# A change to a kernel

A Trainium2 kernel in Tile. Each change is traced through the code before it is run; then its result is given, and at the end why.

## The inputs

From the reference program:

~~~python
D_MODEL = 1024
BATCH = 1
SEQ = 512
DEPTH = 2
GRID_W = 64
CTX_LEN = 256
N_MIXERS = 2
FF_HIDDEN = 2816
RW_HEAD = 64
RW_HEADS = D_MODEL // RW_HEAD
DECAY_LORA = 64
AAA_LORA = 64
GATE_LORA = 160
HY_N_FILT = 2
HY_BANDS = 16
HY_EMB = 2 * HY_BANDS + 1
HY_HID = 64
HY_FAST_DECAY = 0.3
HY_SLOW_DECAY = 1.5
HY_TARGET = 1e-2
NORM_EPS = 1e-6
GN_EPS = 64e-5
N_RWKV = (DEPTH + N_MIXERS - 1) // N_MIXERS
N_HYENA = DEPTH // N_MIXERS
kernel_name = 'hybrid_rwkv7_hyena_diffusion_block'
F32 = jnp.float32
_first_inputs = setup_inputs
~~~

The reference program's inputs, by name, type and shape:

~~~text
x: float32 [1, 512, 1024]
c: float32 [1, 1024]
ctx: float32 [1, 256, 1024]
c_ctx: float32 [1024]
mod_w: float32 [2, 1024, 9216]
mod_b: float32 [2, 9216]
norm_g: float32 [2, 3, 1024]
ffn_w_gu: float32 [2, 2, 1024, 5632]
ffn_w_down: float32 [2, 2, 2816, 1024]
rw_mix: float32 [1, 6, 1024]
rw_w_rkv: float32 [1, 3, 1024, 1024]
rw_w_o: float32 [1, 1024, 1024]
rw_w0: float32 [1, 2, 1024]
rw_w1: float32 [1, 2, 1024, 64]
rw_w2: float32 [1, 2, 64, 1024]
rw_a0: float32 [1, 2, 1024]
rw_a1: float32 [1, 2, 1024, 64]
rw_a2: float32 [1, 2, 64, 1024]
rw_g1: float32 [1, 1024, 160]
rw_g2: float32 [1, 160, 1024]
rw_k_k: float32 [1, 1024]
rw_k_a: float32 [1, 1024]
rw_r_k: float32 [1, 16, 64]
rw_ln_g: float32 [1, 1024]
rw_ln_b: float32 [1, 1024]
hy_w_in: float32 [1, 1024, 3072]
hy_conv_w: float32 [1, 3, 3072]
hy_conv_b: float32 [1, 3072]
hy_f_w1: float32 [1, 33, 64]
hy_f_b1: float32 [1, 64]
hy_f_freq: float32 [1, 2, 64]
hy_f_w2: float32 [1, 64, 64]
hy_f_b2: float32 [1, 64]
hy_f_w3: float32 [1, 64, 2048]
hy_deltas: float32 [1, 2, 1024]
hy_bias: float32 [1, 2, 1024]
hy_w_out: float32 [1, 1024, 1024]
final_g: float32 [1024]
~~~

## The kernel

This version passes the check below. Parts that the changes do not touch are left out, as marked.

~~~python
import math
from contextlib import ExitStack
import numpy as np
import concourse.bass as bass
import concourse.tile as tile
from concourse import mybir
F32 = mybir.dt.float32
F32R = mybir.dt.float32r
I32 = mybir.dt.int32
AF = mybir.ActivationFunctionType
ALU = mybir.AluOpType
AX = mybir.AxisListType
PSUM = bass.MemoryType.PSUM
DRAM = bass.MemoryType.DRAM
P = 128
# ... lines 16 to 19 left out
TL = 512
# ... lines 21 to 27 left out
LA = 11
LDA = 1
SVB = 5
KLB = 2
ET = mybir.EngineType
MS = {ET.PE, ET.DVE}
NPREP = 1.3
MXP = 2
MK = {ET.DVE, ET.Activation}
MKN = (2, 2, 2, 2, 0, 3, 3, 2)
MKO = 5
KW = 5
PQ = 3
WPOOL = True
PB = 2
BF16 = mybir.dt.bfloat16
NVEC = 2
NL = 0
ML = {ET.PE, ET.DVE, ET.Pool}
NZ = 4
NLD = 2
FIRST = {"AG", "KK", "Bc", "L", "Dl"}
NBG = (1, 1, 2)
READY = {39: (4, 5), 43: (3, 6), 47: (7,)}
ZB = 8
THIRD = (2, 3, 6, 7, 9, 10, 12, 13)
HFS = 2
HSK = 3
NI = ((3, 3, 3), (2, 2, 3), (3, 3, 3), (3, 3, 3))
IO, UQ, O1, O2 = 6, 3, 1, 0
NC = TA // 64
LAT = (0, TL, "l")
CTX = (TL, TC, "c")
HALVES = [(0, TL // 2, "l"), (TL // 2, TL // 2, "l")]
_PV = (
    ["c", "cctx"]
    + [f"modb{i}{k}" for i in range(2) for k in range(9)]
    + [f"ng{i}{s}" for i in range(2) for s in range(3)]
    + ["fg"]
    + [f"mix{j}" for j in range(6)]
    + ["w00", "w01", "a00", "a01", "k_k", "k_a", "r_k", "ln_g", "ln_b"]
    + [f"cw{j}{q}" for j in range(3) for q in range(3)]
    + [f"cb{q}" for q in range(3)]
    + ["hb0", "hb1"]
)
PVI = {n: i * DT for i, n in enumerate(_PV)}
NPV = len(_PV) * DT
def pv_vectors(I):
    v = {"c": I["c"][0], "cctx": I["c_ctx"], "fg": I["final_g"]}
    for i in range(2):
        for k in range(9):
            v[f"modb{i}{k}"] = I["mod_b"][i, k * D : (k + 1) * D]
        for s in range(3):
            v[f"ng{i}{s}"] = I["norm_g"][i, s]
    for j in range(6):
        v[f"mix{j}"] = I["rw_mix"][0, j]
    for d in range(2):
        v[f"w0{d}"] = I["rw_w0"][0, d]
        v[f"a0{d}"] = I["rw_a0"][0, d]
        v[f"hb{d}"] = I["hy_bias"][0, d]
    for n in ("k_k", "k_a", "ln_g", "ln_b"):
        v[n] = I["rw_" + n][0]
    v["r_k"] = I["rw_r_k"][0].reshape(-1)
    for q in range(3):
        for j in range(3):
            v[f"cw{j}{q}"] = I["hy_conv_w"][0, j, q * D : (q + 1) * D]
        v[f"cb{q}"] = I["hy_conv_b"][0, q * D : (q + 1) * D]
    return v
CST = {}
def shape_constants():
    r = np.arange(P)
    parts = {}
    parts["ident"] = np.eye(P)
    parts["bo64"] = (r[:, None] // 64 == r[None] // 64) / 64.0
    sel = np.zeros((P, DT, 16))
    for m in range(DT):
        sel[r, m, 2 * m + r // 64] = 1.0
    parts["sel16"] = sel.reshape(P, P)
    sc = np.ones((P, 6, 65))
    sc[:, :, 0] = 0.0
# ... lines 108 to 114 stand in the diff
        CST[n] = (o, a.shape[1])
        o += a.shape[1]
    CST["all"] = (0, o)
    cst = np.concatenate([a.astype(np.float32) for a in parts.values()], axis=1)
    selT = np.zeros((48, DT, P), np.float32)
    for m in range(DT):
        for o in (0, 32):
            selT[o + 2 * m + r // 64, m, r] = 1.0
    return cst, selT.reshape(48, D)
shape_constants()
def hyena_constants():
    L = TL
    t = np.linspace(0.0, 1.0, L, dtype=np.float32)
    band = np.linspace(1e-4, 15, 16, dtype=np.float32)
    ang = (np.float32(2 * math.pi / L) * np.arange(L, dtype=np.float32)[:, None] * band[None]).astype(np.float32)
    z = np.concatenate([t[:, None], np.cos(ang), -np.sin(ang)], axis=1).astype(np.float32)
    negt = -t.reshape(4, P).T
    n = np.arange(256)
    f = np.arange(257)[:, None]
    cm, sm = np.cos(2 * np.pi * f * n / 512), -np.sin(2 * np.pi * f * n / 512)
    fd = np.concatenate([cm[:256], cm[256:257], sm[1:256]])
    w = np.where(f[:256] == 0, 1.0, 2.0) / 512
    idi = w * sm[:256]
    idi[0] = np.cos(np.pi * n) / 512
    idf = np.concatenate([w * cm[:256], idi])
    return z.T, negt, fd.T.astype(np.float32), idf.astype(np.float32)
def host_arrays(I):
    I = {k: np.asarray(v) for k, v in I.items()}
    A = {}
    A["xT"] = I["x"][0].T
    A["ctxT"] = I["ctx"][0].T
    v = pv_vectors(I)
    A["pv"] = np.concatenate([v[n].reshape(DT, P).T for n in _PV], axis=1)
    A["mod_w"] = I["mod_w"]
    A["wgu"] = I["ffn_w_gu"].reshape(4, D, 2 * F)
    A["wd"] = I["ffn_w_down"].reshape(4, F, D)
    A["wrkv"] = I["rw_w_rkv"][0]
    A["wo"] = I["rw_w_o"][0]
    A["lng"] = I["rw_ln_g"]
    A["w1"] = np.concatenate([I["rw_w1"][0, 0], I["rw_w1"][0, 1]], axis=1)
    A["a1"] = np.concatenate([I["rw_a1"][0, 0], I["rw_a1"][0, 1]], axis=1)
    wa2 = np.concatenate([I["rw_w2"][0], I["rw_a2"][0]]).reshape(4, 64, DT, P).transpose(2, 1, 0, 3)
    A["wa2"] = np.concatenate([wa2, wa2], axis=1)
    A["g1"] = I["rw_g1"][0]
    A["g2"] = I["rw_g2"][0]
    A["win"] = I["hy_w_in"][0]
    A["wout"] = I["hy_w_out"][0]
    A["fw1"] = I["hy_f_w1"][0]
    A["fw2"] = I["hy_f_w2"][0]
    A["fw3"] = I["hy_f_w3"][0]
    A["fsm"] = np.stack(
        [I["hy_f_b1"][0], I["hy_f_freq"][0, 0], I["hy_f_b2"][0], I["hy_f_freq"][0, 1]], axis=1
    )
    A["delt"] = I["hy_deltas"][0].reshape(1, 2 * D)
    A["cst"], A["selT"] = shape_constants()
    A["selq"] = np.concatenate([A["selT"][4 * q : 4 * q + 32, q * 256 : q * 256 + 256] for q in range(4)])
    A["zT"], A["negt"], A["fdt"], A["idf"] = hyena_constants()
    A = {k: np.ascontiguousarray(a) for k, a in A.items()}
    for a in A.values():
        assert a.dtype == np.float32
    return A
class Norm:
    def __init__(self, K, X, i, s, segs):
        self.K, self.X, self.i, self.s, self.segs = K, X, i, s, segs
        self.acc, self.y, self.pb = ([None] * len(segs) for _ in range(3))
    def tile(self, tag, shape, h, bufs=1):
        return self.K.gnp.tile(shape, F32, tag=f"{tag}{h}", name=self.K.nm(tag), bufs=bufs)
    def sq(self, h, m):
        nc = self.K.nc
        o, w, _ = self.segs[h]
        src = self.X[m][:, o : o + w]
        if self.acc[h] is None:
            self.acc[h] = self.tile("nacc", [P, w], h)[:, :w]
            nc.scalar.activation(self.acc[h], src, AF.Square)
        else:
            q = self.tile("nsq", [P, max(w for _, w, _ in self.segs)], "", 2)[:, :w]
            nc.scalar.activation(q, src, AF.Square)
            nc.vector.tensor_add(self.acc[h], self.acc[h], q)
    def stat(self, h):
        if self.y[h] is not None:
# ... lines 195 to 204 left out
    def bcast(self, h):
# ... lines 206 to 210 left out
        for j in range(w // P):
            nc.tensor.matmul(
                pt[:, j * P : (j + 1) * P], self.y[h][:, j : j + 1].to_broadcast([P, P]), self.K.ident, start=True, stop=True
            )
        self.pb[h] = self.tile("nacc", [P, w], h)[:, :w]
        nc.scalar.copy(self.pb[h], pt)
# ... lines 217 to 235 left out
class K:
    def __init__(self, tc, A, ctx):
# ... lines 238 to 242 left out
        self.dram = ctx.enter_context(tc.tile_pool(name="scratch", bufs=1, space=DRAM))
# ... lines 244 to 257 left out
    def nm(self, s):
        self.uid += 1
        return f"{s}_{self.uid}"
# ... lines 261 to 314 left out
    def mod_pe(self, i, k, whos=("l", "c")):
# ... lines 316 to 326 left out
        for n in range(2):
            nc.scalar.copy(row[:, n * 512 : (n + 1) * 512], acc[n][:2, :])
# ... lines 329 to 333 left out
    def mod_dve(self, i, k, whos):
        nc = self.nc
        accs = [self.modp.tile([P, D], F32, tag=f"macc{w}", name=self.nm("macc")) for w in whos]
        for q in range(DT):
            raw = self.mod_raw(i, k, q)
            for w, acc in zip(whos, accs):
                sc = self.cs[:, q, (0 if w == "l" else 1)].unsqueeze(1)
# ... lines 341 to 401 left out
    def split(self, hi, lo, src, pool=False):
        self.nc.scalar.copy(hi, src)
# ... lines 404 to 418 left out
    def tail(self, n, xh, xl, post, nxt, later=None, mid=None):
        W = {}
        def mul(m, h):
            o, w, _ = nxt.segs[h]
            wh, wl = W[m // 2]
            c = slice((m % 2) * P, (m % 2 + 1) * P)
# ... lines 425 to 479 left out
    def ffn(self, X, segs, i, s, f, parts, nrm, nxt, first=None):
        nc, tc = self.nc, self.tc
        W = sum(w for _, w, _ in segs)
        with ExitStack() as cx:
# ... lines 484 to 515 left out
            for n in parts:
                dh, dl = [], []
                for jp in range(j0, j0 + n, 2):
# ... lines 519 to 523 left out
                    cs = [slice(jj * P, (jj + 1) * P) for jj in range(2)]
# ... lines 525 to 547 left out
                for mp in range(0, DT, 2):
                    wh, wl = self.wload()
                    for m in (mp, mp + 1):
                        c = slice((m % 2) * P, (m % 2 + 1) * P)
# ... lines 552 to 560 left out
    def scratch(self, name, shape):
        return self.dram.tile(shape, F32, tag=name, name=name)
# ... lines 563 to 570 left out
        nm = lambda n, x: n + "".join(map(str, x))
        self.S_A = {x: self.scratch(nm("S_A", x), [6, P, NP, 2, 64]) for x in gd}
        self.S_K = {x: self.scratch(nm("S_K", x), [6, P, NP, 2, 64]) for x in gd}
    def head_rows(self, pool, tag, ri, n, nt, pad):
# ... lines 575 to 578 left out
        for o in (0, 32):
            nc.scalar.copy(pad[:, :, o : o + n], ri)
        for j0 in range(0, nt, 4):
# ... lines 582 to 585 left out
            c = slice(j0 * P, (j0 + k) * P)
            nc.scalar.copy(out[:, c], pt[:48])
            nc.vector.tensor_sub(out[32:48, c], pt[32:48], out[32:48, c].bitcast(F32))
        return out
    def rwkv_proj(self, X, nrm, xclose):
# ... lines 591 to 594 left out
        with ExitStack() as cx:
# ... lines 596 to 602 left out
            nc.scalar.copy(self.selT, raw)
# ... lines 604 to 616 left out
            def mix_part(t, j, m, lat, ctx):
                mc = slice(m, m + 1)
# ... lines 619 to 657 left out
            def prod(ncols, xh, xl, segs, first=None):
                for c0 in range(0, ncols, 256):
                    cn = min(256, ncols - c0)
                    wh, wl = self.wload()
                    ccs = [slice(c1, min(c1 + P, cn)) for c1 in range(0, cn, P)]
# ... lines 663 to 677 left out
            def first(wh, wl, ccs):
# ... lines 679 to 681 left out
                for q, (o, w, _) in enumerate(both):
                    c = slice(o, o + w)
# ... lines 684 to 688 left out
                    lo = lambda m: nc.vector.tensor_tensor(
                        xl[m][:, c], ts[m][:, c], xh[m][:, c].bitcast(F32), ALU.subtract
                    )
                    stages = [
# ... lines 693 to 695 left out
                        lambda m: nc.scalar.copy(xh[m][:, c], ts[m][:, c]),
# ... lines 697 to 718 left out
            def lora(xs, func, stack):
# ... lines 720 to 730 left out
                for d in range(2):
                    h_, o_ = slice(d * 64, d * 64 + 64), slice(64 - d * 64, P - d * 64)
                    nc.scalar.copy(stack[d][h_], t[h_])
                    nc.gpsimd.tensor_tensor(lo[h_], t[h_], stack[d][h_].bitcast(F32), ALU.subtract)
                    nc.sync.dma_start(t2[o_], lo[h_])
                    nc.scalar.copy(stack[d][o_], t2[o_])
# ... lines 737 to 789 left out
            for m, pts in prod(D, xh, xl, both):
# ... lines 791 to 800 left out
                nc.scalar.copy(vt[:, :TL], p0)
                nc.scalar.copy(vt[:, TL:], p1[:, :TC])
# ... lines 803 to 819 left out
    def rwkv_prep(self, bp):
        nc = self.nc
        cE = 0.5 * math.exp(-0.5)
        W = TA // 2
# ... lines 824 to 828 left out
        def T(tag, w=W, bufs=2):
            return bp.tile([P, W], F32, tag=tag, name=self.nm(tag), bufs=bufs)[:, :w]
        def lora2(m):
# ... lines 832 to 835 left out
            nc.scalar.copy(hi, raw)
# ... lines 837 to 839 left out
        def front(s):
            m, half = s["m"], s["half"]
            mc = slice(m, m + 1)
# ... lines 843 to 845 left out
            k, r = T("k"), T("r", wl)
# ... lines 847 to 852 left out
            kk = s["kk"] = T("kk")
# ... lines 854 to 857 left out
            for d in range(2):
                q = bp.tile([P, nch, 65], F32, tag=f"q{d}", name=self.nm("q"))
                a = T(f"a{d}")
                nc.gpsimd.memset(q[:, :, 0:1], 0.0)
                rows = slice(d * 64, d * 64 + 64)
# ... lines 863 to 874 left out
        def middle(s):
# ... lines 876 to 878 left out
            mc = slice(m, m + 1)
# ... lines 880 to 882 left out
            for d in range(2):
                q, a = s["q"][d], s["a"][d]
                ka, kd = T("ka", W, 1), a
# ... lines 886 to 895 left out
                nc.scalar.copy(self.PC[:, m, d, c0 : c0 + nch].unsqueeze(2), Em[:, :, 64:65])
# ... lines 897 to 904 left out
                rb = T("rb", wl, 1) if d == 0 else r
# ... lines 906 to 909 left out
                for hh in range(2):
                    h_ = slice(hh * 64, hh * 64 + 64)
# ... lines 912 to 923 left out
        def back(s):
# ... lines 925 to 933 left out
            nc.scalar.copy(v, pt)
# ... lines 935 to 949 left out
    def rwkv_scan(self, cx, po):
        nc = self.nc
        pools = [self.pool(n, 1, cx) for n in ("sfirst", "schk")]
        hr = [slice(0, 64), slice(64, P)]
        ysum = po.tile([P, DT, TL], F32, tag="ysum", name="ysum")
        selg = po.tile([P, 256], F32, tag="selg", name="selg")
        def T(shape, tag, bufs=1):
            return pools[tag not in FIRST].tile(shape, F32, tag=tag, name=self.nm(tag), bufs=bufs)
        def flat(ap):
            n = len(ap.shape)
            if n == 3:
                return ap.rearrange("p a b -> p (a b)")
            return ap.rearrange("p a b c -> p (a b c)")
# ... lines 963 to 970 left out
        def load(i):
# ... lines 972 to 975 left out
            c = slice(ch % 6, ch % 6 + 2)
            AG = T([P, 2, 2, NP, 2, 64], "AG", RING)
            KK = T([P, 2, NP, 2, 64], "KK", 2)
            if NLD <= i < RING:
                nc.gpsimd.memset(AG[:, :, :, 0, 0, 0:1], 0.0)
            for hh in range(2):
                z = AG[hr[1 - hh], :, hh].rearrange("p c a s t -> p c (a s t)")
                if i < NZ:
                    nc.scalar.activation(z, self.ones[hr[1 - hh]].unsqueeze(2).to_broadcast([64, 2, NP * P]), AF.Copy, scale=0.0)
                else:
                    nc.gpsimd.memset(z, 0.0)
                nc.sync.dma_start(
                    AG[hr[hh], :, hh].rearrange("p c a s t -> p c (a s t)"),
                    self.S_A[x][c, hr[hh]].rearrange("c p a s t -> p c (a s t)"),
                )
            nc.sync.dma_start(
                KK.rearrange("p c a s t -> p c (a s t)"), self.S_K[x][c].rearrange("c p a s t -> p c (a s t)")
            )
            t.setdefault("ld", {})[g] = (ch, AG, KK)
        def load_v(t, g, ci):
            v = t.setdefault("v", {})[g, ci] = T([P, 2, NP, 64], "SV", SVB)
            for hh in range(2):
                nc.sync.dma_start(
                    v[hr[1 - hh], hh].rearrange("p a v -> p (a v)"),
                    self.S_V[g][t["chs"][ci], hh].rearrange("s a v -> s (a v)"),
                )
        def load_k(t, g, ci):
            ch = t["chs"][ci]
            k = t.setdefault("k", {})[g, ci] = T([P, NP, 2, 64], "KL", KLB)
            nc.sync.dma_start(
                k.rearrange("p a s t -> p (a s t)"),
                self.S_K[g, t["d"], ch // 6][ch % 6].rearrange("p a s t -> p (a s t)"),
            )
        def keys(t, g, ci):
            k = t["k"][g, ci]
            kt = self.ps()
            for p_ in range(NP):
                nc.tensor.transpose(kt[:, p_ * P : (p_ + 1) * P], k[:, p_].rearrange("p s t -> p (s t)"), self.ident)
            KT = t.setdefault("KT", {})[g, ci] = T([P, NP, 2, 64], "KT", 2)
            nc.scalar.copy(flat(KT), kt)
        ev = []
        def evacs(n):
            for _ in range(n):
                if ev:
                    ev.pop(0)()
        def causal(dst, src, d, ns, base):
            nc.scalar.copy(dst, src)
            nc.gpsimd.affine_select(
                out=dst, in_=dst, compare_op=ALU.is_ge, fill=0.0, base=base,
                pattern=[[0, NP], [1, ns], [1 if d == 0 else -1, 64]], channel_multiplier=-1 if d == 0 else 1,
            )
        def stage_a(t, g, ci, lead):
            d = t["d"]
            ch = t["chs"][ci]
            ch0, AG, KK = t["ld"][g]
            c = ch - ch0
            u = 2 * g + ci
            ns = 2 if ch < 8 else 1
            if u == 0:
                t["Bc"] = T([P, 4, NP, 64], "Bc", 3)
                t["ops"] = {}
            Bc = t["Bc"]
            Hu = T([P, NP, 64], "Hu", RKT) if ns == 2 else None
            if lead and count[0] % 3:
                sc = self.ps().rearrange("p (a h s t) -> p a h s t", a=NP, h=2, s=1)
            else:
                sc = self.psc.tile([P, NP, 2, 2, 64], F32, tag="sc", name=self.nm("sc"))
            for p_ in range(NP):
                nc.tensor.matmul(
                    sc[:, p_, :, :ns, :], KK[:, c, p_].rearrange("p s t -> p (s t)"), AG[:, c, :, p_, :ns, :],
                    start=True, stop=True,
                )
            t["ops"][g, ci] = (AG[:, c], Hu)
            def evac(hh):
                h_, o_ = hr[hh], hr[1 - hh]
                nc.scalar.copy(Bc[h_, u], sc[h_, :, hh, 0, :])
                causal(AG[o_, c, hh, :, :ns], sc[o_, :, hh, :ns, :], d, ns, -1)
                if ns == 2:
                    causal(Hu[h_].unsqueeze(2), sc[h_, :, hh, 1:2, :], d, 1, 0)
            for hh in range(2):
# ... lines 1056 to 1077 stand in the diff
            Lf = L.rearrange("p a r -> p (a r)")
            o = 1 if d == 0 else 32
            piv = bass.AP(Lf.tensor, Lf.offset + o, [list(Lf.ap[0]), [66, 16]])
            T1f = T1.rearrange("p a r -> p (a r)")
            z = bass.AP(T1f.tensor, T1f.offset + 1 - d, [list(T1f.ap[0]), [34, 16]])
            nc.vector.tensor_tensor(T1, L2[:, :, 1 - d], piv.unsqueeze(2).to_broadcast([P, 16, 32]), ALU.mult)
            nc.vector.memset(z, 0.0)
            yield
            nc.vector.tensor_tensor(L2[:, :, d], L2[:, :, d], T1, ALU.subtract)
            yield
            for q in range(0, 32, 2) if d == 0 else range(31, 0, -2):
                q2 = q + 1 if d == 0 else q - 1
                r1 = slice(q + 1, 32) if d == 0 else slice(0, q)
                r2 = slice(q + 2, 32) if d == 0 else slice(0, q - 1)
                js = slice(0, q // 2 + 1) if d == 0 else slice(q // 2, 16)
                n, w1, w2 = js.stop - js.start, r1.stop - r1.start, r2.stop - r2.start
                for tm, p, rs, w in ((T2, q2, r2, w2), (T1, q, r1, w1)):
                    if w:
                        nc.vector.tensor_tensor(
                            tm[:, js, rs], L[:, p, rs].unsqueeze(1).to_broadcast([P, n, w]),
                            Dl[:, js, p : p + 1].to_broadcast([P, n, w]), ALU.mult,
                        )
                yield
                for tm, rs, w in ((T2, r2, w2), (T1, r1, w1)):
                    if w:
                        nc.vector.tensor_tensor(Dl[:, js, rs], Dl[:, js, rs], tm[:, js, rs], ALU.subtract)
                yield
        def halves(d):
            lo, hi = (0, 1) if d == 0 else (1, 0)
            lrs = [slice(hh * 64 + lo * 32, hh * 64 + lo * 32 + 32) for hh in range(2)]
            hrs = [slice(hh * 64 + hi * 32, hh * 64 + hi * 32 + 32) for hh in range(2)]
# ... lines 1109 to 1134 stand in the diff
            t["NX"] = Dlo = T([P, 16, 32], "Dlo", 1)
            for hh in range(2):
                nc.vector.transpose(Dlo[lrs[hh]], XTc[lrs[hh], :, lc])
        def off1(t):
            lrs, hrs, lc, hc = halves(t["d"])
            Bcc = t["Bc"].rearrange("p c a t -> p (c a) t")
            Dlo = NX = t["NX"]
            px = self.ps().rearrange("p (a t) -> p a t", a=16)
            for cp in range(16):
                for hh in range(2):
                    nc.tensor.matmul(px[hrs[hh], cp], Bcc[lrs[hh], cp, hc], Dlo[lrs[hh], cp], start=True, stop=True)
            for hh in range(2):
                nc.scalar.copy(NX[hrs[hh]], px[hrs[hh]])
        def off2(t):
            lrs, hrs, lc, hc = halves(t["d"])
            XTc = t["XT"].rearrange("p c a t -> p (c a) t")
            NX = t["NX"]
            px = self.ps().rearrange("p (a t) -> p a t", a=16)
            for cp in range(16):
                for hh in range(2):
                    nc.tensor.matmul(px[lrs[hh], cp], NX[hrs[hh], cp], XTc[hrs[hh], cp, hc], start=True, stop=True)
            for hh in range(2):
                nc.scalar.activation(XTc[lrs[hh], :, hc], px[lrs[hh]], AF.Copy, scale=-1.0)
        S = {}
        pss, psy = ([self.pst.tile([P, 2, NP, 64], F32, tag=f"{n}{d}", name=f"{n}{d}", bufs=1) for d in range(2)] for n in ("pss", "psy"))
        def carry(t, g, ci):
            d, ch = t["d"], t["chs"][ci]
            SV = t["v"][g, ci]
            if t["b"] == 0 and ci == 0:
                S[d, g] = None
                for hh in range(2):
                    nc.gpsimd.memset(SV[hr[hh], hh], 0.0)
                return
            Sn, pch = S[d, g]
            pci = pch if d == 0 else ch
            pc = self.PC[:, g * NP : (g + 1) * NP, d, pci : pci + 1]
            for hh in range(2):
                nc.vector.tensor_mul(SV[hr[hh], hh], Sn[hr[hh]], pc[hr[hh]].to_broadcast([64, NP, 64]))
            nc.gpsimd.tensor_tensor(Sn, Sn, pc.to_broadcast([P, NP, 64]), ALU.mult)
        def rhs(t, g, ci):
            SV, (AG, Hu) = t["v"][g, ci], t["ops"][g, ci]
            rp = pss[g][:, t["d"]]
            for p_ in range(NP):
                for hh in range(2):
                    nc.tensor.matmul(rp[hr[hh], p_], AG[:, hh, p_, 0], SV[:, hh, p_], start=True, stop=True)
            R = t["R"] = T([P, NP, 64], f"RHS{t['d']}", 1)
            nc.scalar.copy(R, rp)
            if t["chs"][ci] < 8:
                yp = psy[t["d"]][:, g]
                for p_ in range(NP):
                    for hh in range(2):
                        nc.tensor.matmul(yp[hr[hh], p_], SV[:, hh, p_], AG[:, hh, p_, 1], start=g == 0 and p_ == 0, stop=False)
        def solve(t, g, ci):
            SV, R = t["v"][g, ci], t["R"]
            up = pss[g][:, t["d"]]
            for p_ in range(NP):
                for hh in range(2):
                    nc.tensor.matmul(up[hr[hh], p_], t["XT"][hr[hh], 2 * g + ci, p_], R[hr[hh], p_], start=True, stop=True)
            for hh in range(2):
                nc.scalar.activation(SV[hr[hh], hh], up[hr[hh]], AF.Copy, scale=-1.0)
        def advance(t, g, ci):
            d, ch = t["d"], t["chs"][ci]
            UV, (AG, Hu), KT = t["v"][g, ci], t["ops"][g, ci], t["KT"][g, ci]
            sp = pss[g][:, d]
            for p_ in range(NP):
                for hh in range(2):
                    nc.tensor.matmul(sp[hr[hh], p_], KT[:, p_, hh], UV[:, hh, p_], start=True, stop=True)
            if S[d, g] is None:
                Sn = T([P, NP, 64], f"Sn{d}{g}", 1)
                nc.vector.tensor_copy(Sn, sp)
            else:
                Sn = S[d, g][0]
                nc.vector.tensor_add(Sn, sp, Sn)
            S[d, g] = (Sn, ch)
            if ch < 8:
                yp = psy[d][:, g]
                for p_ in range(NP):
                    for hh in range(2):
                        h_ = hr[hh]
                        nc.tensor.matmul(yp[h_, p_], UV[h_, hh, p_], Hu[h_, p_], start=False, stop=g == 1 and p_ == NP - 1)
                if g == 1:
                    ys, yp = ysum[:, :, ch * 64 : ch * 64 + 64], psy[d].rearrange("p g a t -> p (g a) t")
                    if (ch <= 4) == (d == 0):
                        nc.scalar.copy(ys, yp)
                    else:
                        nc.vector.tensor_add(ys, ys, yp)
        def gate():
# ... lines 1222 to 1234 left out
            for m in range(DT):
                t = raw()
                mc = slice(m * P, (m + 1) * P)
                cs = [slice(0, P), slice(P, 2 * P)]
# ... lines 1239 to 1246 left out
                for o in (0, 256):
                    c = slice(o, o + 256)
# ... lines 1249 to 1252 left out
                    nc.scalar.copy(g[:, c], pt)
# ... lines 1254 to 1258 left out
        def post(chs, wp, tg):
            cs = [slice(ch * 64, ch * 64 + 64) for ch in chs]
# ... lines 1261 to 1263 left out
            def loads(c):
# ... lines 1265 to 1268 left out
                nc.gpsimd.tensor_tensor(v, v, self.pv("ln_b").unsqueeze(2).to_broadcast([P, DT, 64]), ALU.add)
# ... lines 1270 to 1295 left out
            for j in range(n):
                nc.gpsimd.tensor_tensor(
                    rq[:, j], ri[:, j * 64 : j * 64 + 64].unsqueeze(1).to_broadcast([P, 4, 64]),
                    self.c("rows").unsqueeze(2).to_broadcast([P, 4, 64]), ALU.mult,
# ... lines 1300 to 1360 left out
        for n in range(-LA, 4 * M + 5):
            if n == NL:
                yield
            if n == 0:
                nc.sync.dma_start(selg, self.A["selq"])
                lng = ysum[:, 0, :256]
                for q in range(4):
                    nc.sync.dma_start(lng[q * 32 : q * 32 + 32], self.A["lng"][:, q * 256 : q * 256 + 256].to_broadcast([32, 256]))
# ... lines 1369 to 1425 left out
        left = sorted(set(range(8)) - {ch for chs in READY.values() for ch in chs}, reverse=True)
        yield ysum, lambda wp: skew([post((ch,), wp, str(ch)) for ch in left], 2)
    def rwkv_out(self, X, w, nxt, ysum, post):
        nc = self.nc
        with ExitStack() as cx:
# ... lines 1431 to 1436 left out
            def parts(h):
                o, w, _ = nxt.segs[h]
                c = slice(o, o + w)
# ... lines 1440 to 1501 left out
    def hyena_filters(self, fd, sp, mkwp, ps):
# ... lines 1503 to 1505 left out
        c1 = float(np.float32(6.28125))
        c2 = float(np.float32(np.float32((TWO_PI - c1) * 2**20).astype(np.int32) * 2.0**-20))
        c3 = float(np.float32(TWO_PI - c1 - c2))
        MAGIC = 1.5 * 2**23
        LIM = float(np.nextafter(np.float32(math.pi), np.float32(0)))
# ... lines 1511 to 1517 left out
        nc.sync.dma_start(delt, A["delt"].to_broadcast([P, 2 * D]))
# ... lines 1519 to 1540 left out
        for n in range(2):
            for hf in range(2):
# ... lines 1543 to 1557 left out
                for q in range(2):
                    G = wp.tile([P, 6, 512], F32, tag="G", name=self.nm("G"))
                    for bl in range(2):
                        for im in range(2):
# ... lines 1562 to 1567 left out
                            if bl == 0:
                                nc.scalar.copy(dst, pt)
# ... lines 1570 to 1573 left out
                            if q == 0 and im and bl == 0:
                                g0i = wp.tile([P, 512], F32, tag="g0i", name=self.nm("g0i"))
                                nc.scalar.copy(g0i, pt)
# ... lines 1577 to 1595 left out
    def hyena(self, X, nrm, xclose, newX):
# ... lines 1597 to 1606 left out
        with ExitStack() as cx:
# ... lines 1608 to 1619 left out
            def token_major(m, u, vt):
# ... lines 1621 to 1623 left out
                c = slice((m % 4) * P, (m % 4 + 1) * P)
                pv = pt.rearrange("p (a c) -> p a c", a=4)
                nc.scalar.copy(vt[0][:, :, c], pv)
                nc.vector.tensor_sub(vt[1][:, :, c], pv, vt[0][:, :, c].bitcast(F32))
            vts = {}
            with ExitStack() as c1:
# ... lines 1630 to 1647 left out
                for q in qs[:2]:
                    for mp in range(0, DT, 2):
                        wh, wl = self.wload()
                        cs = [slice(mm * P, (mm + 1) * P) for mm in range(2)]
# ... lines 1652 to 1679 left out
            def last():
                for mp in range(0, DT, 2):
                    wh, wl = self.wload()
                    for mm in range(2):
                        c = slice(mm * P, (mm + 1) * P)
# ... lines 1685 to 1689 left out
            def spectra(n, hf, vt, Z):
                for q in range(2):
# ... lines 1692 to 1694 left out
                    for bl in range(2):
                        for im in range(2):
                            pt = self.ps()
                            ft = q + 2 * im
                            c = slice(ft * P, (ft + 1) * P)
# ... lines 1700 to 1725 left out
            def inverse(n, hf, Z, mm):
                pt = self.ps()
                c = slice(mm * P, (mm + 1) * P)
# ... lines 1729 to 1738 left out
                nc.vector.scalar_tensor_tensor(z, z, self.pv(f"hb{n}")[:, m : m + 1], pt, ALU.mult, ALU.add)
# ... lines 1740 to 1861 left out
def kernel(**inputs):
# ... lines 1863 to 1871 left out
    return np.ascontiguousarray(r.results[0]["out_0"].T)[None]
~~~

## The check

Each version is built for the chip and then run in the instruction-level simulator with its race detector on. The run must end, and the outputs must be finite and agree with the reference within bounds. A version can fail by a data race, a semaphore race, a deadlock, NaN or inf, wrong values, a read of memory that it has not written, or a refusal by the build. The simulator fills memory that was never written with NaN and refuses most reads of bytes that still belong to an earlier tile. Tile gives a tile its slot at its first write; tiles of one tag take their slots in the order in which the code first writes them, while other ready work may be reordered; a deadlock over slots is found when the kernel is built.

## Change 1, to the kernel above

~~~diff
--- before.py
+++ after.py
@@ -108,7 +108,7 @@
     parts["scan"] = sc.reshape(P, 390)
     parts["rows"] = r[:, None] // 32 == np.arange(4)
     parts["sgn"] = (1.0 - 2.0 * (r % 2)).reshape(P, 1)
-    j = 2 * np.arange(16)[None, :, None] + (r // 64)[:, None, None]
+    j = 2 * np.arange(16)[None, :, None] + (r // 16 % 2)[:, None, None]
     parts["id32"] = (np.arange(32)[None, None, :] == j).reshape(P, 512)
     o = 0
     for n, a in parts.items():
@@ -1056,22 +1056,21 @@
                 ev.append(lambda hh=hh: evac(hh))
         def lanes(t):
             Bcc = t["Bc"].rearrange("p c a t -> p (c a) t")
-            lin = self.dram.tile([64, 1024], F32, tag=f"lin{t['i'] % 2}", name=self.nm("lin"))
+            t["Dl"] = Dl = T([P, 16, 32], "Dl", 2)
+            BD = t["BD"] = Dl.rearrange("p a r -> p (a r)").rearrange("p (t c) -> p t c", c=16)
             for hb in range(4):
-                nc.sync.dma_start(
-                    bass.AP(lin.tensor, lin.offset + hb * 16384, [(32, 32), (1024, 16), (1, 32)]),
-                    Bcc[hb * 32 : hb * 32 + 32, :, (hb % 2) * 32 : (hb % 2) * 32 + 32],
-                )
-            t["lin"] = lin
+                r, b = slice(hb * 32, hb * 32 + 32), (hb % 2) * 32
+                nc.scalar.copy(BD[r].rearrange("p t c -> p c t"), Bcc[r, :, b : b + 32])
         def lanes2(t):
-            lin = t["lin"]
             L = T([P, 32, 32], "L", 2)
-            nc.sync.dma_start(flat(L), bass.AP(lin.tensor, lin.offset, [(0, 2), (1024, 64), (1, 1024)]))
-            Dl = T([P, 16, 32], "Dl", 2)
+            nc.vector.transpose(
+                L.rearrange("p r (h c) -> p r h c", h=2), t["BD"].unsqueeze(2).to_broadcast([P, 32, 2, 16])
+            )
+            Dl = t["Dl"]
             nc.scalar.copy(flat(Dl), self.c("id32"))
             t["L"] = (L, Dl)
         def invert(t):
-            d = t["d"]
+            d = 1 - t["d"]
             L, Dl = t["L"]
             T1, T2 = T([P, 16, 32], "Tm1", 1), T([P, 16, 32], "Tm2", 1)
             L2 = L.rearrange("p (a b) r -> p a b r", b=2)
@@ -1109,26 +1108,18 @@
             return lrs, hrs, slice(lo * 32, lo * 32 + 32), slice(hi * 32, hi * 32 + 32)
         def unlane(t):
             L, Dl = t["L"]
-            lrs, hrs, lc, hc = halves(t["d"])
-            lout = self.dram.tile([64, 1024], F32, tag=f"lout{t['i'] % 2}", name=self.nm("lout"))
-            for pr in range(2):
-                nc.sync.dma_start(
-                    bass.AP(lout.tensor, lout.offset + pr * 32, [(1024, 64), (64, 16), (1, 32)]), Dl[pr * 64 : pr * 64 + 64]
-                )
-            t["lout"] = lout
+            XD = L[:, :16]
+            nc.vector.transpose(XD, Dl)
+            t["XD"] = XD.rearrange("p a (h c) -> p a h c", h=2)
         def unlane2(t):
-            lout = t["lout"]
             lrs, hrs, lc, hc = halves(t["d"])
             t["XT"] = XT = T([P, 4, NP, 64], "XT", 3)
             XTc = XT.rearrange("p c a t -> p (c a) t")
             for hh in range(2):
                 nc.gpsimd.memset(XTc[hrs[hh], :, lc], 0.0)
             for hb in range(4):
-                b = (hb % 2) * 32
-                nc.sync.dma_start(
-                    XTc[hb * 32 : hb * 32 + 32, :, b : b + 32],
-                    bass.AP(lout.tensor, lout.offset + hb * 16384, [(32, 32), (1024, 16), (1, 32)]),
-                )
+                r, b = slice(hb * 32, hb * 32 + 32), (hb % 2) * 32
+                nc.scalar.copy(XTc[r, :, b : b + 32], t["XD"][r].rearrange("p a h c -> p c (a h)"))
         def off0(t):
             lrs, hrs, lc, hc = halves(t["d"])
             XTc = t["XT"].rearrange("p c a t -> p (c a) t")
~~~

### Trace

1. The diff, hunk by hunk:
   - `id32`: the parity in `j` changes from `r // 64` to `r // 16 % 2`.
   - `lanes`: the DRAM tile `lin*` goes. A `Dl` tile (tag "Dl", 2 slots) is allocated here, viewed as `BD` [P,32,16], and filled by four ScalarE copies.
   - `lanes2`: the load of `L` becomes a VectorE transpose from a broadcast of `BD`. `Dl` is then overwritten with `id32`.
   - `invert`: `d` becomes `1 - t["d"]`.
   - `unlane`: `lout*` goes. `L[:, :16]` receives the transpose of `Dl`.
   - `unlane2`: four DMAs become four ScalarE copies from `t["XD"]`.

2. Old layout. `lin` had row `hb*16 + cp` and inner offset `32*r + t`, so L[lane, r, t] = Bcc[32hb+r, cp, b+t]. There were 64 lanes, held twice, at `pr = partition // 64`. Copy `pr` held inverse rows j = 2a+pr. `lout` at `pr*32 + a*64` gave XT[32hb+j, cp, b+q] = Dl[j, q].

3. New `lanes`. For hb=0, r=0:32, b=0; for hb=1, r=32:64, b=32; for hb=3, r=96:128, b=32. The output view `"p t c -> p c t"` is [32,16,32], and the input `Bcc[r, :, b:b+32]` is [32,16,32]. So BD[32hb+r, t, c] = Bcc[32hb+r, c, b+t]. The four blocks cover all 128 partitions and all 32·16 = 512 elements of `Dl`, so no NaN stays for the transpose to read.

4. New `lanes2`. The input is [P,32,2,16], flat index 32t + 16h + c, with step 0 on h. The Trainium skill states that the VectorE transpose gives independently transposed 32x32 blocks. Block t in quadrant hb takes column f = 16h+c to partition 32hb+16h+c and row r to position r. So L[32hb+16h+c, t, r] = Bcc[32hb+r, c, b+t]. The output view [P,32,2,16] has equal shape and is contiguous, so position r = 16h'+c' is exactly the inner 32. Each lane holds the transposed matrix, twice, with copy index h = partition // 16 % 2. Partition 0 has h=0, 17 has h=1, 47 has h=0 and 127 has h=1; `id32` uses that same expression. The parity fits the new lanes.

5. Does the flipped direction fit? For old d=0, the loop subtracts `L[q, r]*Dl[j, q]` for r>q, so X = (I+N)^-1 with N strictly upper. The new L is the transpose, where the same numbers sit at row > column. Direction 1 uses r<q: L'[q, r] = L[r, q] with r<q. The result is X transposed. Old d=1 becomes direction 0 in the same way.

6. Does the pairing preamble follow the flip? Direction 1: `o = 32` with step 66 picks L'[1,0], L'[3,2], ..., L'[31,30]. `L2[:, :, 0]` is the even row, scaled by that pivot and subtracted from odd row `L2[:, :, 1]`. `z` starts at 0 with step 34, hence T1[a, 2a] = 0, which preserves the pivot. Direction 0: `o = 1`, T1 offset 1, preserving L'[2a, 2a+1]. `Bc` is copied unmasked, so the other triangle holds finite values that no used slice touches.

7. Loop trips in direction 1.
   - First, q=31: q2=30, js=15:16, r1=0:31, r2=0:30. Rows j=30 and 31 exist by then, one in each h copy.
   - Middle, q=15: q2=14, js=7:16, r1=0:15, r2=0:14.
   - Last, q=1: q2=0, js=0:16, r1=0:1, r2 empty and skipped by `if w`.
   - Direction 0 ends at q=30: q2=31, js=0:16, r1=31:32, r2 empty.
   The row ranges depend only on j//2, so relocating the parity to h leaves them valid.

8. `unlane`. Dl[32hb+16h+c, a, q] = X'[2a+h, q] = X[q, 2a+h]. The transpose puts it at XD[32hb+q, a, 16h+c]. `unlane2` writes XTc[32hb+q, c, b+2a+h] from it. In `"p a h c -> p c (a h)"`, a steps 32 and h steps 16, so the merge is one step of 16 over 32 elements. At q=5, a=3, h=1 the target column is b+7 and the value is X[5,7]. This equals the old XT content for both directions.

9. Who writes each remaining part of XT? `unlane2` covers the diagonal blocks, GpSimd zeroes `hrs, lc`, and `off2` writes `lrs, hc`. The memset and the copies share no bytes. `off0` reads `lrs, lc`, which the copies filled.

10. Could `id32` overwrite `BD` before the transpose reads it? ScalarE writes the same `Dl` tile that VectorE reads. Both go through views of one tile, so the tracked write-after-read makes the copy wait. Similarly, `XD` overwrites `L` only after the `invert` reads; both are tracked accesses on VectorE, and the semaphore need of a same-engine dependency is Tile's. The waits removed with the DMAs belonged to `lin` and `lout` and to the DMAs' own accesses of `Bc`, `Dl`, `L` and `XT`; the new edges are the SBUF tile dependencies.

11. Can slots deadlock? `Dl` is now taken at `lanes` and held through `unlane`; `L` is held through the copies of `unlane2`. The driving loop is left out. Item i+2 needs the `Dl` and `L` of item i released. Those accessors need only item i's own tiles and single-slot `Tm1`/`Tm2`, whose order is i before i+1. Every slot edge points to an earlier item; none of item i's work needs `Dl(i+2)`. No cycle appears in the printed lines.

12. Could `evac` still be pending when `lanes` is called? The call site is left out, but `lanes` reads the same `Bcc` at the same point as its removed DMAs, and `Bc` is still a tracked tile. The needed bytes are unchanged.

13. Legality. ScalarE reads and writes SBUF at partition starts 0, 32, 64, 96 with fp32; strides cost only speed. The VectorE transposes have 1024 and 512 elements per partition, whole 32-blocks, and three free dims at most. The step-0 input dim only repeats a read. `off0` already transposes fp32 [32,16,32]. Whether the builder objects to the four-dim broadcast form, the Trainium skill does not say; the pattern itself fits start plus step/count pairs.

14. Space and numerics: no tag grows, and the DRAM scratch shrinks. Each transposed inverse is computed with the same fp32 elimination, column order replacing row order, so rounding differs only slightly.

15. Forecast: layout, parity, direction and return transpose compose to the old XT. The riskiest new access is the broadcast transpose into `L`, closed by `id32` using `r // 16 % 2` together with `d = 1 - t["d"]`. Reuse of `Dl` and `L` is covered by tile dependencies. A pass is expected, with the remaining doubt on the build's view of the broadcast transpose and the unprinted schedule.

Verdict before the run: it passes the check (chance of passing: 84 in 100).

### Result

The version passed the check. It also gave the right result on a Trainium2 chip.

## Why change 1 passed

A near version was refused by the build:

~~~text
ValueError: Not enough space for pool "schk" with 65 kb per partition, max_allocated=0 in MemoryType.SB. There was 57.71875 kb per partition left
  Pool allocated at kernel.py:247
  line 1859, in kernel: build(tc, args, out)
  line 1791, in build: with ExitStack() as ctx:
~~~

From that version to this one:

~~~diff
--- before.py
+++ after.py
@@ -1057,5 +1057,6 @@
         def lanes(t):
             Bcc = t["Bc"].rearrange("p c a t -> p (c a) t")
-            BD = t["BD"] = T([P, 32, 16], "BD", 2)
+            t["Dl"] = Dl = T([P, 16, 32], "Dl", 2)
+            BD = t["BD"] = Dl.rearrange("p a r -> p (a r)").rearrange("p (t c) -> p t c", c=16)
             for hb in range(4):
                 r, b = slice(hb * 32, hb * 32 + 32), (hb % 2) * 32
@@ -1066,5 +1067,5 @@
                 L.rearrange("p r (h c) -> p r h c", h=2), t["BD"].unsqueeze(2).to_broadcast([P, 32, 2, 16])
             )
-            Dl = T([P, 16, 32], "Dl", 2)
+            Dl = t["Dl"]
             nc.scalar.copy(flat(Dl), self.c("id32"))
             t["L"] = (L, Dl)
@@ -1108,6 +1109,7 @@
         def unlane(t):
             L, Dl = t["L"]
-            t["XD"] = XD = T([P, 16, 2, 16], "XD", 2)
-            nc.vector.transpose(XD.rearrange("p a h c -> p a (h c)"), Dl)
+            XD = L[:, :16]
+            nc.vector.transpose(XD, Dl)
+            t["XD"] = XD.rearrange("p a (h c) -> p a h c", h=2)
         def unlane2(t):
             lrs, hrs, lc, hc = halves(t["d"])
~~~

The version holds because the new on-chip route takes no new memory. `BD` is a view of the `Dl` tile that `lanes` takes with `T([P, 16, 32], "Dl", 2)`, and the way back reuses `L` through `XD = L[:, :16]`.

The near version allocated both: `T([P, 32, 16], "BD", 2)` and `T([P, 16, 2, 16], "XD", 2)`. Each slot is 512 fp32, or 2 KiB per partition, so each tag costs 4 KiB. Neither name is in `FIRST`, so `pools[tag not in FIRST]` puts both in "schk", the pool that the message names. It asked for 65 KiB with 57.71875 left, 7.28125 too much. Without both tags "schk" needs 57 KiB and fits with 0.71875 KiB (736 bytes) to spare; dropping only one leaves 61 and still fails. `Dl` and `L` are in `FIRST` and keep their sizes.

The rule is the message's space check; the sizes come from the code.

The reuse stays correct because each overwrite is a tracked write after read: `id32` enters `Dl` after the transpose has read `BD`, and `XD` enters `L` after `invert` has read it. The values are right because the transposed matrix is matched by `d = 1 - t["d"]`, and the 16-lane copies by `r // 16 % 2`.

The trace in hindsight. The forecast was right. Steps 3 to 8 decided the values, step 10 the reuse of `Dl` and `L`, and step 14 the space with "no tag grows".

No step that the forecast rests on is false. One clause of step 6 is too wide: the preamble's `L2[:, :, 1 - d]` and `L2[:, :, d]` take all 32 columns, so they do read and write the other triangle. Only the slices of the loop leave it out, and the values there never reach `Dl`.

Step 14 forms no total, so the 736-byte margin stayed unseen; its statement is enough for this version. Step 15 names the broadcast transpose as the riskiest access, while the neighbouring failure was space.

Step 11 rested on the left-out driving loop. Step 12 rested on the left-out call site. Step 13 left the build's view of the broadcast operand open. The result settles that this build accepts it and finds no slot cycle, and the chip run gave the right result with it.

To carry over. When a DRAM round trip is replaced by on-chip transposes, add up the staging tiles per pool as slots times bytes; where they are aliased onto existing tiles instead, check that each alias is written only after the last read of the old content and that lane parity and loop direction follow the transposed layout.
